# A change to a kernel

A Trainium2 kernel in raw Bass. Each change is traced through the code before it is run; then its result is given, and at the end why.

## The inputs

From the reference program:

~~~python
D_MODEL = 1024
BATCH = 1
SEQ = 1024
DEPTH = 1
DEC_BATCH = 8
DEC_SEQ = 8
PAST_LEN = 1024
PAGE_SIZE = 128
D_MIX = D_MODEL
H_DIFF = 4
QK_HEAD_DIM = D_MIX // 16
V_HEAD_DIM = 2 * QK_HEAD_DIM
DIFF_WIDTH = H_DIFF * V_HEAD_DIM
A_GROUPS = 4
A_WIDTH = D_MIX - DIFF_WIDTH
A_GROUP_DIM = A_WIDTH // A_GROUPS
CHUNK = 128
Q_COLS = H_DIFF * 2 * QK_HEAD_DIM
K_COLS = Q_COLS
V_COLS = DIFF_WIDTH
IN_COLS = Q_COLS + K_COLS + V_COLS + 2 * A_WIDTH
D_FF = 11 * D_MODEL // 4
CONV_W = 3
REL_BUCKETS = 32
REL_MAX_EXACT = REL_BUCKETS // 2
REL_MAX_DIST = 128
Q_BLOCK = 128
NORM_EPS = 1e-6
SUBLN_EPS = 1e-5
NEG_INF = -1e30
kernel_name = "hymba_diffattn_chunkmlp_convffn_step"
_drawn_inputs = setup_inputs
def setup_inputs(seed: int = 0) -> dict:
    key = jax.random.key(seed)
    ks = jax.random.split(key, 32)
    f = jnp.float32
    n_pages = PAST_LEN // PAGE_SIZE
    n_pool = (DEC_BATCH * n_pages * 5) // 4
    def nrm(k, shape, scale=1.0):
        return jax.random.normal(k, shape, f) * scale
    def gain(k, shape):
        return 1.0 + 0.05 * jax.random.normal(k, shape, f)
    page_table = jax.random.permutation(ks[5], n_pool)[:DEC_BATCH * n_pages]
    page_table = page_table.reshape(DEC_BATCH, n_pages).astype(jnp.int32)
    return {
        "x_prompt": nrm(ks[0], (BATCH, SEQ, D_MODEL)),
        "x_sample": nrm(ks[1], (DEC_BATCH, DEC_SEQ, D_MODEL)),
        "cache_k": nrm(ks[2], (DEPTH, n_pool, PAGE_SIZE, H_DIFF, 2 * QK_HEAD_DIM)),
        "cache_v": nrm(ks[3], (DEPTH, n_pool, PAGE_SIZE, H_DIFF, V_HEAD_DIM)),
        "state_conv": nrm(ks[4], (DEPTH, DEC_BATCH, CONV_W - 1, 2 * D_FF)),
        "page_table": page_table,
        "rel_bias": nrm(ks[6], (REL_BUCKETS, H_DIFF), 0.5),
        "norm_mix_pre": gain(ks[7], (DEPTH, D_MODEL)),
        "norm_mix_post": gain(ks[8], (DEPTH, D_MODEL)),
        "norm_ffn_pre": gain(ks[9], (DEPTH, D_MODEL)),
        "norm_ffn_post": gain(ks[10], (DEPTH, D_MODEL)),
        "w_in": nrm(ks[11], (DEPTH, D_MODEL, IN_COLS), D_MODEL ** -0.5),
        "lambda_q1": nrm(ks[12], (DEPTH, QK_HEAD_DIM), 0.1),
        "lambda_k1": nrm(ks[13], (DEPTH, QK_HEAD_DIM), 0.1),
        "lambda_q2": nrm(ks[14], (DEPTH, QK_HEAD_DIM), 0.1),
        "lambda_k2": nrm(ks[15], (DEPTH, QK_HEAD_DIM), 0.1),
        "subln_gain": gain(ks[16], (DEPTH, V_HEAD_DIM)),
        "sgu_ln_gain": gain(ks[17], (DEPTH, A_WIDTH)),
        "sgu_ln_bias": nrm(ks[18], (DEPTH, A_WIDTH), 0.02),
        "w_spatial": nrm(ks[19], (DEPTH, A_GROUPS, CHUNK, CHUNK), CHUNK ** -0.5),
        "b_spatial": 1.0 + nrm(ks[20], (DEPTH, A_GROUPS, CHUNK), 0.02),
        "w_out": nrm(ks[21], (DEPTH, D_MIX, D_MODEL), D_MIX ** -0.5),
        "w_up": nrm(ks[22], (DEPTH, D_MODEL, 2 * D_FF), D_MODEL ** -0.5),
        "conv_w": nrm(ks[23], (DEPTH, CONV_W, 2 * D_FF), CONV_W ** -0.5),
        "conv_b": nrm(ks[24], (DEPTH, 2 * D_FF), 0.02),
        "w_down": nrm(ks[25], (DEPTH, D_FF, D_MODEL), D_FF ** -0.5),
    }
def setup_inputs(seed=0):
    import zlib
    import numpy as np
    out = dict(_drawn_inputs(seed))
    spreads = {}
    factors = {'lambda_q2': 64.0,
     'sgu_ln_bias': 2.993,
     'b_spatial': 15.268,
     'conv_b': 3.468,
     'lambda_q1': 4.275,
     'subln_gain': 5.384}
    for name, (base, spread) in spreads.items():
        noise = np.random.default_rng([zlib.crc32(name.encode()), seed]).standard_normal(out[name].shape)
        drawn = base * np.exp(spread * noise) if base else spread * noise
        out[name] = __import__('jax').numpy.asarray(drawn.astype(out[name].dtype))
    for name, factor in factors.items():
        out[name] = (out[name] * factor).astype(out[name].dtype)
    return out
~~~

## The kernel

This version passes the check below. Parts that the changes do not touch are left out, as marked.

~~~python
import math
from contextlib import ExitStack
import numpy as np
import concourse.bass as bass
from concourse import mybir
ALU = mybir.AluOpType
ACT = mybir.ActivationFunctionType
AX = mybir.AxisListType
F32 = mybir.dt.float32
F32R = mybir.dt.float32r
I32 = mybir.dt.int32
P = 128
D = 1024
KD = D // P
SEQ = 1024
QB = SEQ // P
NB, DS = 8, 8
NS = NB * DS
NTOK = NS + SEQ
CW = 364
NPAD = 3 * CW
STEPS = SEQ // P + 1
H, DH, DV = 4, 64, 128
# ... lines 24 to 26 left out
AW = 512
# ... lines 28 to 34 left out
def rows(s):
    return P if s < STEPS - 1 else NS
def cols(s):
    return slice(NS + P * s, NS + P * (s + 1)) if s < STEPS - 1 else slice(0, NS)
def wide(s):
    return cols(s) if s < STEPS - 1 else slice(0, P)
# ... lines 41 to 72 left out
def _program(ctx, nc, x_prompt, x_sample, cache_k, cache_v, state_conv, page_table, rel_bias,
# ... lines 74 to 81 left out
    class Region:
        def __init__(self, start, end):
            self.at, self.end = start, end
        def put(self, name, shape, dt=F32):
            t = at(name, self.at, shape, dt)
            self.at += (int(np.prod(shape[1:])) * 4 + 31) // 32 * 32
            assert self.at <= self.end, (name, self.at, self.end)
            return t
# ... lines 90 to 151 left out
    R2 = proj.at
    v_all = at("v_all", R2 - STEPS * AW * 4, [P, STEPS, AW])
    GC = 256
# ... lines 155 to 221 left out
    x_res = prj.put("x_res", [P, 2, D])
    prj = Region(R1, R2 - STEPS * AW * 4)
    y_nrm = prj.put("y_nrm", [P, 2, D])
    x_mid = prj.put("x_mid", [P, 2, D])
    s_sq = at("s_sq", S_SQ, [P, 512])
    prj = Region(V1, BIAS + 4 * D)
    x2_nrm = prj.put("x2_nrm", [P, 2, D])
    junk2 = prj.put("junk2", [P, D])
    KEEP_STATES = prj.at
    st_nat = prj.put("st_nat", [P, 6, P])
    cw_nat = prj.put("cw_nat", [2 * JF, 4, P])
    wu_raw = prj.put("wu_raw", [P, 2, KD, P])
    conv_place = Region(prj.at, TOP)
# ... lines 235 to 253 stand in the diff
        return ctx.enter_context(nc.semaphore(name))
    dve_step, pool_step = sem("dve_step"), sem("pool_step")
# ... lines 256 to 266 left out
    xt_ready = sem("xt_ready")
    xt_hi_ready = sem("xt_hi_ready")
    xt_lo_ready = sem("xt_lo_ready")
# ... lines 270 to 322 left out
    GROUPS = [("va", 0), ("va", 1), ("u", 0), ("u", 1), ("k", 0), ("k", 1), ("q", 0), ("q", 1), ("v", 0), ("v", 1)]
# ... lines 324 to 329 stand in the diff
            jobs += [(kind, g, half, 0, s) for s in range(STEPS)]
# ... lines 331 to 342 left out
    bank_of = [4 + n % 4 if n < STEPS else n % 8 for n in range(len(jobs))]
# ... lines 344 to 359 left out
    OB = 4
# ... lines 361 to 415 left out
    ynrm_ready = sem("ynrm_ready")
    xmid_ready = sem("xmid_ready")
    xmid_stored = [sem(f"xmid_stored{i}") for i in range(2)]
# ... lines 419 to 428 left out
    wu_lo_ready = sem("wu_lo_ready")
# ... lines 430 to 437 left out
    h_ready = sem("h_ready")
    hs_ready = sem("hs_ready")
    silu_ready = sem("silu_ready")
# ... lines 441 to 446 stand in the diff
    ylast_stored = sem("ylast_stored")
# ... lines 448 to 475 left out
    FIRST_K = [5, 4, 3, 2, 1, 6, 7, 0]
# ... lines 477 to 488 stand in the diff
    YJ = 2 * STEPS
    block = ctx.enter_context(nc.Block())
    def iterations(eng, body):
        body(0, True, False)
        with eng.Fori(1, NIT - 1) as i:
            body(i, False, False)
        body(NIT - 1, False, True)
# ... lines 496 to 509 left out
    def load_w(sp, p):
        kind, half = GROUPS[p // 2]
        c0 = W_COL[kind] + GC * half
        src = w_in[0, 512 * (p % 2):512 * (p % 2 + 1), c0:c0 + GC].rearrange("(k p) c -> p k c", p=P)
        sp.dma_start(w_raw[:, p % 2], src).then_inc(w_loaded[p % 2], 16)
# ... lines 515 to 527 left out
    def _(sp):
# ... lines 529 to 618 left out
        for t in range(STEPS + 1):
# ... lines 620 to 633 left out
            if t >= 1:
                sp.wait_ge(xmid_ready, t)
                sp.dma_start(y_out[TILES[t - 1]], x_mid[0:rows(t - 1), (t - 1) % 2, :]).then_inc(xmid_stored[(t - 1) % 2], 16)
# ... lines 637 to 640 left out
        sp.wait_ge(xt_lo_ready, 2 * STEPS + 2 * STEPS)
        for i in range(2):
            sp.wait_ge(xmid_stored[i], 16 * ((STEPS + 1 - i) // 2))
        sp.dma_start(gain[:], norm_ffn_post[0:1, :].to_broadcast([P, D])).then_inc(gain_loaded, 16)
        def load_ffn(i, first, last):
            for t in range(2 if first else 0, 4):
                sp.wait_ge(wu_lo_ready, 4 * i + t - 1)
                c0 = (t % 2) * FF + P * (t // 2) + 2 * P * i
                src = w_up[0, :, bass.ds(c0, P)].rearrange("(k p) c -> p k c", p=P)
                sp.dma_start(wu_raw[:, t % 2], src).then_inc(w_loaded[t % 2], 16)
            for e in range(2):
                if not first:
                    sp.wait_ge(wd_lo_ready, 2 * i + e - 1)
                sp.dma_start(wd_raw[:, e, :], w_down[0, bass.ds(2 * P * i + P * e, P), :]).then_inc(wd_loaded[e], 16)
        iterations(sp, load_ffn)
        def store_states(j, q):
            sp.wait_ge(st_taken, 2 + j + 1)
            n = min(8, 2 * JF - 8 * q)
# ... lines 659 to 664 stand in the diff
            store_states(4 + j, q)
        sp.wait_ge(st_taken, 2 + 7)
# ... lines 667 to 671 left out
    def _(act):
        def take_job(n):
            kind, g, half, f, c = jobs[n]
            act.wait_ge(job_ready, n + 1)
            if kind == "va":
                nc.scalar.activation(va[0:rows(c), c, GC * half:GC * half + GC], PS[0:rows(c), bank_of[n], 0:GC],
# ... lines 678 to 684 left out
            else:
                if c >= 2:
                    act.wait_ge(krow_stored[c % 2], 16 * (c // 2))
                nc.scalar.copy(k_rows[0:rows(c), c % 2, :], PS[0:rows(c), bank_of[n], :]).then_inc(act_took, 1)
                act.wait_ge(act_took, took[n][1])
                act.dma_start(k_out[c], k_rows[0:rows(c), c % 2, :]).then_inc(krow_stored[c % 2], 16)
        def xt_hi(s):
            for h in range(2):
                act.wait_ge(xt_ready, 2 * s + h + 1)
                src = PS[:, (2 * s + h) % 4, :].rearrange("p (k t) -> p k t", k=4)[:, :, 0:rows(s)]
# ... lines 695 to 728 left out
        for n, (kind, g, half, f, c) in enumerate(jobs):
# ... lines 730 to 740 left out
        def take_keys(n):
# ... lines 742 to 745 left out
            src = PS[:, ring_bank("key", n), :].rearrange("p (h t) -> p h t", h=H)
            nc.scalar.copy(kt[:, u % 2, :, P * p:P * p + P], src).then_inc(kt_ready[0], 1)
        def exponent(i, m):
# ... lines 749 to 754 left out
            dst = prob0[:, i % 2, 0:w] if m == 0 else prob1[:, 0:w]
# ... lines 756 to 861 left out
        split_place(0, slice(0, 4))
# ... lines 863 to 872 left out
        split_place(1)
        split_ahead(2)
# ... lines 875 to 883 stand in the diff
            r, j = rows(t), Y_BANK[t % 2]
            if t + 2 < STEPS:
# ... lines 886 to 891 stand in the diff
            if t >= 1:
                act.wait_ge(ssq_ready, STEPS + t)
            nc.scalar.activation(junk2[0:r, :], PS[0:r, j:j + 2, :].rearrange("p a b -> p (a b)"), ACT.Square,
# ... lines 895 to 909 stand in the diff
                n = 4 * i + t + ahead
# ... lines 911 to 913 left out
                nc.scalar.copy(wu_hi[:, (t + ahead) % 2], wu_raw[:, (t + ahead) % 2]).then_inc(wu_hi_ready, 1)
            if first:
# ... lines 916 to 918 left out
            for t in range(3 if last else 4):
# ... lines 920 to 924 left out
                nc.scalar.copy(h[:].rearrange("p (c t) -> p c t", c=3), PS[:, 3 * half:3 * half + 3, 0:CW]).then_inc(h_ready, 1)
                nc.scalar.copy(hsw[:, half, e, :, 2:], PS[:, 3 * half, 0:NS].rearrange("p (b q) -> p b q", b=NB)).then_inc(hs_ready, 1)
                if not first or t >= 2:
                    act.wait_ge(prod_ready if half == 0 else g_lo_ready, 2 * i + e)
                act.wait_ge(h_ready, 4 * i + t + 1)
                if half == 0 and (not first or t >= 2):
                    act.wait_ge(silu_ready, 2 * i + e)
                tap, bias = cwi[:, 2, half, e:e + 1], cwi[:, 3, half, e:e + 1]
                nc.scalar.activation(conv[:, half, :], h[:, 0:NTOK], ACT.Identity, bias=bias, scale=tap).then_inc(conv_ready, 1)
                if not (last and t >= 2):
                    split(t, 2)
                if half == 0:
                    act.wait_ge(tap_ready, 4 * i + t + 1)
                    nc.scalar.activation(conv[:, 0, :], conv[:, 0, :], ACT.Silu).then_inc(silu_ready, 1)
                else:
# ... lines 940 to 946 stand in the diff
                            nc.scalar.copy(wd_hi[:, k, :], wd_raw[:, k, :]).then_inc(wd_hi_ready, 1)
        iterations(act, ffn_act)
        def last_up(c):
# ... lines 950 to 956 stand in the diff
            act.wait_ge(h_ready, 4 * NIT + c)
            nc.scalar.activation(conv[:, 1, KEPT[c]], h_sb[1][:, KEPT[c]], ACT.Identity, bias=cwi[:, 3, 1, 1:2],
                                 scale=cwi[:, 2, 1, 1:2]).then_inc(conv_ready, 1)
        def last_hi(c):
# ... lines 961 to 967 stand in the diff
        last_up(0)
        last_up(1)
        last_hi(0)
# ... lines 971 to 979 stand in the diff
                act.wait_ge(ssq_ready, 2 * STEPS + t)
            nc.scalar.activation(conv[0:r, 0, 0:D], y_acc[0:r, s, :], ACT.Square, accum_out=ssq[0:r, s:s + 1]).then_inc(ssq_ready, 1)
        for j, q in enumerate(STATES_LAST):
            n = min(8, 2 * JF - 8 * q)
            act.wait_ge(st_turned, 2 + 6)
            nc.scalar.copy(st_nat[0:16 * n, q, :], PS[0:16 * n, 2, P * j:P * j + P]).then_inc(st_taken, 1)
        act.wait_ge(st_turned, 2 + 7)
        nc.scalar.copy(cw_nat[:, 0:2, :], PS[0:2 * JF, 3, 0:2 * P].rearrange("p (r c) -> p r c", r=2)).then_inc(st_taken, 1)
        for half in range(2):
            act.wait_ge(fout_ready, half + 1)
            act.dma_start(y_out[STEPS - 2][:, 512 * half:512 * half + 512],
                          y_acc[:, STEPS - 2, 512 * half:512 * half + 512]).then_inc(ylast_stored, 16)
    @block.gpsimd
    def _(pool):
# ... lines 994 to 1000 left out
        for a in (act_hi, act_lo):
            nc.gpsimd.memset(a[:, :, NTOK:].bitcast(F32), 0.0).then_inc(pad_zero, 1)
        pool.wait_ge(const_ready, 3)
        nc.gpsimd.tensor_copy(identr[:], ident[:]).then_inc(const_ready, 1)
        def root(src, dst, i, n, scale, eps, done_sem):
            nc.gpsimd.tensor_scalar(mean_sq[0:n, i:i + 1], src, scale, eps, ALU.mult, ALU.add).then_inc(pool_step, 1)
            own_step(pool, pool_step)
            nc.gpsimd.tensor_tensor(dst, mean_sq[0:n, i:i + 1], neg_half[0:n], ALU.pow).then_inc(done_sem, 1)
# ... lines 1009 to 1048 left out
        def root2(src, mean, dst, t, src_sem, n, done_sem):
# ... lines 1050 to 1053 left out
            nc.gpsimd.tensor_tensor(dst[0:r, c], mean[0:r, c], neg_half[0:r], ALU.pow).then_inc(done_sem, 1)
# ... lines 1055 to 1062 left out
        pool.wait_ge(xt_lo_ready, 2 * STEPS + 2 * STEPS)
        for i in range(2):
            pool.wait_ge(xmid_stored[i], 16 * ((STEPS + 1 - i) // 2))
        nc.gpsimd.memset(y_acc[:], 0.0).then_inc(yacc_zero, 1)
# ... lines 1067 to 1081 left out
        iterations(pool, ffn_pool)
        pool.wait_ge(tap_ready, 4 * NIT + 2)
# ... lines 1084 to 1093 stand in the diff
            pool.wait_ge(ssq_ready, 2 * STEPS + t + 1)
            nc.gpsimd.tensor_scalar(mean_sq[0:r, c], ssq[0:r, c], 1.0 / D, EPS, ALU.mult, ALU.add).then_inc(pool_step, 1)
# ... lines 1096 to 1099 left out
    def _(dve):
# ... lines 1101 to 1106 left out
        def lam_tables():
# ... lines 1108 to 1112 left out
            nc.vector.tensor_reduce(lam_sum, lam_prod[:], AX.X, ALU.add).then_inc(lam_step, 1)
# ... lines 1114 to 1116 left out
        def xt_lo(s):
            for h in range(2):
                src = PS[:, (2 * s + h) % 4, :].rearrange("p (k t) -> p k t", k=4)[:, :, 0:rows(s)]
                dve.wait_ge(xt_hi_ready, 2 * s + h + 1)
                nc.vector.tensor_tensor(act_lo[:, 4 * h:4 * h + 4, cols(s)], src,
                                        act_hi[:, 4 * h:4 * h + 4, cols(s)].bitcast(F32),
                                        ALU.subtract).then_inc(xt_lo_ready, 1)
# ... lines 1124 to 1164 left out
        for n, (kind, g, half, f, c) in enumerate(jobs):
# ... lines 1166 to 1177 left out
            if kind in ("q", "k"):
                w = KEPT[c].stop - KEPT[c].start
                dst = (qT if kind == "q" else kT)[:, 2 * half + f, KEPT[c]]
# ... lines 1181 to 1233 left out
        def take_keys(n):
# ... lines 1235 to 1238 left out
            src = PS[:, ring_bank("key", n), :].rearrange("p (h t) -> p h t", h=H)
            nc.vector.tensor_copy(kt[:, u % 2, :, P * p:P * p + P], src).then_inc(kt_ready[1], 1)
        def place_queries():
            dve.wait_ge(qp_zero, 1)
            dve.wait_ge(sqk_ready, 2)
            for b2 in range(2):
                for m in range(2):
                    d = slice(DH * m, DH * m + DH)
                    dst = qp[d].rearrange("p (r b) h c -> p r b h c", b=2)[:, :, b2, :, 16 * b2 + DS * m:16 * b2 + DS * m + DS]
                    src = sq[d].rearrange("p h (r b q) -> p r b h q", b=2, q=DS)[:, :, b2]
# ... lines 1249 to 1369 left out
        take_rows(NB // 2 - 1)
        dve.wait_ge(gain_loaded, 48)
# ... lines 1372 to 1382 stand in the diff
            r, j = rows(t), Y_BANK[t % 2]
# ... lines 1384 to 1392 stand in the diff
            dve.wait_ge(ynrm_ready, t + 1)
            dve.wait_ge(xres_loaded[t % 2], 16 * (t // 2 + 1))
            if t >= 2:
                dve.wait_ge(xmid_stored[t % 2], 16 * (t // 2))
                dve.wait_ge(nrm_ready, STEPS + t - 1)
            nc.vector.tensor_tensor(x_mid[0:r, t % 2, :], y_nrm[0:r, t % 2, :], x_res[0:r, t % 2, :], ALU.add).then_inc(xmid_ready, 1)
# ... lines 1399 to 1406 left out
            if t == 2:
                for g in range(2):
                    dve.wait_ge(oturn_ready, g + 1)
                    src = PS[:, 1 + g, :].rearrange("p (b h c) -> p h b c", b=4, h=H)[:, :, :, 0:DS]
                    dst = res[:, 0:H, 4 * DS * g:4 * DS * g + 4 * DS].rearrange("p h (b q) -> p h b q", b=4)
# ... lines 1412 to 1419 stand in the diff
            n = min(32, 2 * JF - 32 * b)
            nc.vector.tensor_copy(stT[:, 32 * b:32 * b + n], PS[:, 6 + b, 0:16 * n].rearrange("p (j b r) -> p j b r", b=NB, r=2)).then_inc(st_taken, 1)
        dve.wait_ge(cw_turned, 1)
# ... lines 1423 to 1432 stand in the diff
                if t == 1:
                    for _, n in zip(range(most), adds):
                        add_down(YJ * i - YJ, n)
            def split(t, ahead):
                dve.wait_ge(wu_hi_ready, 4 * i + t + ahead + 1)
                q = (t + ahead) % 2
                nc.vector.tensor_tensor(wu_lo[:, q], wu_raw[:, q], wu_hi[:, q].bitcast(F32), ALU.subtract).then_inc(wu_lo_ready, 1)
            for t in range(3 if last else 4):
                e, half = t // 2, t % 2
                u = 4 * i + t
                h = h_sb[half]
# ... lines 1444 to 1446 left out
                nc.vector.scalar_tensor_tensor(conv[:, half, NS + 1:], h[:, NS:NTOK - 1], w1, conv[:, half, NS + 1:],
                                               ALU.mult, ALU.add).then_inc(tap1_ready, 1)
                some_adds(t, 2)
                nc.vector.tensor_copy(cpw[:, half, e, :], h[:, NTOK - 2:NTOK]).then_inc(tap1_ready, 1)
                dve.wait_ge(hs_ready, u + 1)
                smp_c = conv[:, half, 0:NS].rearrange("p (b q) -> p b q", b=NB)
                nc.vector.scalar_tensor_tensor(smp_c, hsw[:, half, e, :, 1:DS + 1], w1, smp_c, ALU.mult, ALU.add).then_inc(tap1_ready, 1)
                dve.wait_ge(tap1_ready, 3 * u + 3)
                nc.vector.scalar_tensor_tensor(smp_c, hsw[:, half, e, :, 0:DS], w0, smp_c, ALU.mult, ALU.add).then_inc(stap_ready, 1)
                some_adds(t, 1)
                dve.wait_ge(stap_ready, u + 1)
                nc.vector.scalar_tensor_tensor(conv[:, half, NS + 2:], h[:, NS:NTOK - 2], w0, conv[:, half, NS + 2:],
                                               ALU.mult, ALU.add).then_inc(tap_ready, 1)
# ... lines 1460 to 1463 left out
                if half == 1:
                    dve.wait_ge(silu_ready, 2 * i + e + 1)
                    dve.wait_ge(tap_ready, u + 1)
# ... lines 1467 to 1473 stand in the diff
                            nc.vector.tensor_tensor(wd_lo[:, k, :], wd_raw[:, k, :], wd_hi[:, k, :].bitcast(F32), ALU.subtract).then_inc(wd_lo_ready, 1)
        dve.wait_ge(xt_lo_ready, 2 * STEPS + 2 * STEPS)
        dve.wait_ge(st_taken, 2)
        dve.wait_ge(cw_taken, 1)
        for bank in (6, 7):
            nc.vector.memset(PS[:, bank, :], 0.0).then_inc(ybank_free, 1)
        dve.wait_ge(yacc_zero, 1)
        iterations(dve, ffn_dve)
        def last_taps(c):
            w1, w0 = cwi[:, 1, 1, 1:2], cwi[:, 0, 1, 1:2]
            n, m = KEPT[c].start, KEPT[c].stop
            h, g = h_sb[1], conv[:, 1, :]
            done = 3 * (4 * NIT - 1)
            dve.wait_ge(conv_ready, 4 * NIT + c)
            a = max(n, NS + 1)
            nc.vector.scalar_tensor_tensor(g[:, a:m], h[:, a - 1:m - 1], w1, g[:, a:m], ALU.mult, ALU.add).then_inc(tap1_ready, 1)
            if c == 0:
                dve.wait_ge(hs_ready, 4 * NIT)
                smp_c = g[:, 0:NS].rearrange("p (b q) -> p b q", b=NB)
                nc.vector.scalar_tensor_tensor(smp_c, hsw[:, 1, 1, :, 1:DS + 1], w1, smp_c, ALU.mult, ALU.add).then_inc(tap1_ready, 1)
            if c == 2:
                nc.vector.tensor_copy(cpw[:, 1, 1, :], h[:, NTOK - 2:NTOK]).then_inc(tap1_ready, 1)
            dve.wait_ge(tap1_ready, done + (2, 3, 5)[c])
            if c == 0:
                nc.vector.scalar_tensor_tensor(smp_c, hsw[:, 1, 1, :, 0:DS], w0, smp_c, ALU.mult, ALU.add).then_inc(stap_ready, 1)
            a = max(n, NS + 2)
            nc.vector.scalar_tensor_tensor(g[:, a:m], h[:, a - 2:m - 2], w0, g[:, a:m], ALU.mult, ALU.add).then_inc(tap_ready, 1)
        def last_prod(c):
            dve.wait_ge(silu_ready, 2 * NIT)
            dve.wait_ge(stap_ready, 4 * NIT)
            dve.wait_ge(tap_ready, 4 * NIT + c)
# ... lines 1505 to 1511 stand in the diff
        last_lo(0)
# ... lines 1513 to 1515 left out
        last_prod(2)
# ... lines 1517 to 1538 stand in the diff
            cs = slice(512 * half, 512 * half + 512)
            final_norm(STEPS - 1, cs)
            dve.wait_ge(ynrm_ready, 2 * STEPS + half)
            nc.vector.tensor_tensor(y_acc[:, STEPS - 2, cs], y_acc[:, STEPS - 2, cs], x_last[:, cs], ALU.add).then_inc(fout_ready, 1)
    @block.tensor
    def _(pe):
# ... lines 1545 to 1550 left out
        def project(n):
# ... lines 1552 to 1559 left out
            if kind == "krow":
                if c == 0:
                    pe.wait_ge(dve_took, last_k_took)
                for h in range(H):
                    mm = nc.tensor.transpose(PS[0:rows(c), bank_of[n], P * h:P * h + P], kT[:, h, cols(c)], ident[:])
            elif kind == "gate":
# ... lines 1566 to 1568 left out
                r, w = rows(c), wsT if c < STEPS - 1 else wbT
                for a in range(AG):
                    mm = nc.tensor.matmul(PS[:, bank_of[n], P * a:P * a + r], va[0:r, c, P * a:P * a + P], w[:, a, :],
                                          start=True, stop=True)
            else:
                if kind in ("va", "v"):
                    out, stat, mov = PS[:, bank_of[n], 0:GC], wide(c), slice(0, GC)
# ... lines 1576 to 1583 stand in the diff
                        pe.wait_ge(w_lo_ready, 2)
                    mm = nc.tensor.matmul(out, lhs, rhs, start=(i == 0), stop=(i == len(pairs) - 1))
# ... lines 1586 to 1588 left out
        for s in range(STEPS):
            pe.wait_ge(nrm_ready, s + 1)
            for h in range(2):
                j = 2 * s + h
                if j >= 4:
                    pe.wait_ge(xt_lo_ready, j - 3)
# ... lines 1595 to 1599 left out
            if s == 0:
                pe.wait_ge(xt_lo_ready, 2)
                project(0)
            if s >= 2:
                pe.wait_ge(xt_lo_ready, 2 * s)
                project(s - 1)
        pe.wait_ge(gate_loaded, 16 * (4 + NB))
        pe.wait_ge(xt_lo_ready, 2 * STEPS - 2)
# ... lines 1608 to 1611 left out
        pe.wait_ge(xt_lo_ready, 2 * STEPS)
# ... lines 1613 to 1619 left out
        def scores(i):
# ... lines 1621 to 1634 left out
            parts = [(0, min(edge, w))] + [(edge, w)] * (w > edge)
# ... lines 1636 to 1670 left out
        def turn_out(g):
# ... lines 1672 to 1677 left out
            first = min(width(OB * g), width(OB * g + OB - 1))
# ... lines 1679 to 1763 left out
        def turn_x2(t):
            pe.wait_ge(nrm_ready, STEPS + t + 1)
            if t == 0:
# ... lines 1767 to 1778 stand in the diff
        def out_products(t, k, first, last):
            for half in range(2):
                for j, (a, w) in enumerate(((act_hi, wo_hi[:, k]), (act_hi, wo_lo[k]), (act_lo, wo_hi[:, k]))):
                    mm = nc.tensor.matmul(PS[:, Y_BANK[t % 2] + half, :], a[:, k, wide(TILES[t])], w[:, 512 * half:512 * half + 512],
                                          start=(first and j == 0), stop=(last and j == 2))
            return mm
        for t in range(STEPS):
            if t >= 1:
                pe.wait_ge(act_ready, t + 2)
            if t >= 2:
                pe.wait_ge(ynrm_ready, t - 1)
            for j, k in enumerate(FIRST_K if t == 0 else range(KD)):
                if t == 0:
                    pe.wait_ge(wo_lo_ready, WO_SPLIT.index(k) + 1)
                    pe.wait_ge(act_ready, 1 if j < 2 else 2)
                if t == 0 and j == KD - 1:
# ... lines 1795 to 1800 stand in the diff
                smp_weigh(NB - 2)
                smp_weigh(NB - 1)
            if t == 2:
                turn_rows(0)
# ... lines 1805 to 1811 stand in the diff
            n = min(8, 2 * JF - 8 * q)
            mm = nc.tensor.transpose(PS[:, 6 + q // 4, P * (q % 4):P * (q % 4) + 16 * n], st_nat[0:16 * n, q, :], ident[0:16 * n, 0:16 * n])
# ... lines 1814 to 1817 left out
            mm = nc.tensor.transpose(PS[:, 7, CW_AT + 2 * JF * w:CW_AT + 2 * JF * (w + 1)], cw_nat[:, w, :], ident[0:2 * JF, 0:2 * JF])
        mm.then_inc(cw_turned, 1)
# ... lines 1820 to 1834 stand in the diff
                half = t % 2
                if t == 2 and not first:
                    down_share(i - 1)
                if first and t == 1:
                    pe.wait_ge(st_taken, 2)
                    pe.wait_ge(cw_taken, 1)
                pe.wait_ge(wu_lo_ready, 4 * i + t + 1)
                if not first or t >= 2:
                    pe.wait_ge(h_ready, 4 * i + t - 1)
                    pe.wait_ge(hs_ready, 4 * i + t - 1)
                if last and t == 3:
                    pe.wait_ge(cs_kept, 4 * (NIT - 1))
# ... lines 1847 to 1853 stand in the diff
                mm.then_inc(up_ready, 1)
        def turn_states(q, bank, j):
# ... lines 1856 to 1875 stand in the diff
            if t == 2:
                pe.wait_ge(hs_ready, 4 * NIT)
            if t == 3:
                pe.wait_ge(h_ready, 4 * NIT + 2)
# ... lines 1880 to 1888 stand in the diff
        pe.wait_ge(ybank_free, YJ * (NIT - 1) + 2 + 2 * STEPS - 4)
        for j, q in enumerate(STATES_LAST):
# ... lines 1891 to 1898 left out
_OUTS = [(1, SEQ, D), (NB, DS, D), (1, 1, SEQ, H, 2 * DH), (1, 1, SEQ, H, DV), (1, 1, 2, 2 * FF),
         (1, NB, DS, H, 2 * DH), (1, NB, DS, H, DV), (1, NB, 2, 2 * FF), (1, NB, DS, AW)]
# ... lines 1901 to 1918 left out
~~~

## The check

Each version is built for the chip and then run in the instruction-level simulator with its race detector on. The run must end, and the outputs must be finite and agree with the reference within bounds. A version can fail by a data race, a semaphore race, a deadlock, NaN or inf, wrong values, a read of memory that it has not written, or a refusal by the build. The simulator fills memory that was never written with NaN and refuses most reads of bytes that still belong to an earlier tile.

## Change 1, to the kernel above

~~~diff
--- before.py
+++ after.py
@@ -235,19 +235,21 @@
     ffn = Region(R0, KEEP_STATES)
     y_acc = ffn.put("y_acc", [P, STEPS, D])
     wd_raw = ffn.put("wd_raw", [P, 2, D])
-    wd_hi = ffn.put("wd_hi", [P, 2, D], F32R)
-    wd_lo = ffn.put("wd_lo", [P, 2, D], F32R)
-    wu_hi = ffn.put("wu_hi", [P, 2, KD, P], F32R)
-    wu_lo = ffn.put("wu_lo", [P, 2, KD, P], F32R)
     stT = ffn.put("stT", [P, 48, NB, 2])
     cpT = ffn.put("cpT", [P, 2 * JF, 2])
     cw = ffn.put("cw", [P, 4, 2, JF])
     cwi = ffn.put("cwi", [P, 4, 2, 2])
     hsw = ffn.put("hsw", [P, 2, 2, NB, 2 + DS])
     cpw = ffn.put("cpw", [P, 2, 2, 2])
+    WU_AT = R2 - STEPS * AW * 4
+    ffn = Region(WU_AT, KEEP_STATES)
+    wu_hi = ffn.put("wu_hi", [P, 2, KD, P], F32R)
+    wu_lo = ffn.put("wu_lo", [P, 2, KD, P], F32R)
+    wd_hi = ffn.put("wd_hi", [P, 2, D], F32R)
+    wd_lo = ffn.put("wd_lo", [P, 2, D], F32R)
     h_sb = [ffn.put("h_gate", [P, NPAD]), at("h_up", SCRATCH, [P, NPAD])]
-    g_hi = ffn.put("g_hi", [P, 2, NTOK], F32R)
-    g_lo = ffn.put("g_lo", [P, 2, NTOK], F32R)
+    g_hi = ffn.put("g_hi", [P, 2, NS + NTOK], F32R)
+    g_lo = ffn.put("g_lo", [P, 2, SEQ], F32R)
     conv = conv_place.put("conv", [P, 2, NTOK])
     PS = ctx.enter_context(nc.psum_tensor("PS", [P, 8, 512], F32))
     def sem(name):
@@ -324,6 +326,8 @@
     W_COL = {"va": AC, "u": UC, "k": KC, "q": QC, "v": VC}
     CHUNKS = [slice(CW * c, CW * (c + 1)) for c in range(3)]
     KEPT = [slice(CW * c, min(CW * (c + 1), NTOK)) for c in range(3)]
+    def kept(c):
+        return KEPT[c].stop - KEPT[c].start
     jobs = []
     for g, (kind, half) in enumerate(GROUPS):
         if kind in ("va", "v"):
@@ -441,6 +445,10 @@
     prod_ready = sem("prod_ready")
     g_hi_ready = sem("g_hi_ready")
     g_lo_ready = sem("g_lo_ready")
+    gs_lo_ready = sem("gs_lo_ready")
+    fold_loaded = sem("fold_loaded")
+    fold_ready = sem("fold_ready")
+    wo_used = sem("wo_used")
     down_ready = sem("down_ready")
     ybank_free = sem("ybank_free")
     xlast_loaded = sem("xlast_loaded")
@@ -477,12 +485,17 @@
     def ring_bank(kind, n):
         return 4 + ring.index((kind, n)) % 2
     Y_BANK = [4, 6]
-    TURN_BANK = [0, 3, 1, 2]
+    def turn_bank(t, h):
+        if t == STEPS - 2:
+            return 4 + h
+        return [0, 3, 1, 2][(2 * t + h) % 4]
     CW_AT = 192
     LAST_TILES = [STEPS - 1] + list(range(STEPS - 1))
     LAST_BANK = [0, 6, 2, 4]
     STATES_FIRST, STATES_LAST = (0, 1, 3, 4), (2, 5)
+    NORM_POS = [1, 2, 3, 0, 4, 5, 6, 7, 8]
     x_last = wd_raw[:, 0, :]
+    y_fold = wd_raw[0:NS, 1, :]
     def last_chunk(s):
         return (wide(s).stop - 1) // CW
     NIT = JF // 2
@@ -659,6 +672,8 @@
             sp.dma_start(state_rows(conv_sample, q, n), st_nat[0:16 * n, q, :]).then_inc(cs_stored, 16)
         sp.wait_ge(wd_lo_ready, 2 * NIT)
         sp.dma_start(x_last, y_out[STEPS - 2]).then_inc(xlast_loaded, 16)
+        sp.wait_ge(ybank_free, YJ * (NIT - 1) + 2 + 2)
+        sp.dma_start(y_fold, y_acc[NS:P, STEPS - 1, :]).then_inc(fold_loaded, 16)
         for j, q in enumerate(STATES_FIRST):
             store_states(j, q)
         for j, q in enumerate(STATES_LAST):
@@ -875,9 +890,10 @@
         def x2_hi(t):
             for h in range(2):
                 act.wait_ge(xt_ready, 2 * STEPS + 2 * t + h + 1)
-                src = PS[:, TURN_BANK[(2 * t + h) % 4], :].rearrange("p (k t) -> p k t", k=4)[:, :, 0:rows(t)]
+                src = PS[:, turn_bank(t, h), :].rearrange("p (k t) -> p k t", k=4)[:, :, 0:rows(t)]
                 nc.scalar.copy(act_hi[:, 4 * h:4 * h + 4, cols(TILES[t])], src).then_inc(xt_hi_ready, 1)
         def wu_hi_first(half):
+            act.wait_ge(wo_used, 1)
             act.wait_ge(w_loaded[half], UP_BASE + 16)
             nc.scalar.copy(wu_hi[:, half], wu_raw[:, half]).then_inc(wu_hi_ready, 1)
         for t in range(STEPS):
@@ -886,6 +902,9 @@
                 split_place(t + 2)
             if t + 3 < STEPS:
                 split_ahead(t + 3)
+            if t == STEPS - 1:
+                wu_hi_first(0)
+                wu_hi_first(1)
             act.wait_ge(y_ready, t + 1)
             if t == 0:
                 act.wait_ge(pv_ready, NB)
@@ -895,15 +914,13 @@
                                  accum_out=ssq2[0:r, t:t + 1]).then_inc(yssq_ready, 1)
             if t == STEPS - 1:
                 x2_hi(t - 2)
-                x2_hi(t - 1)
-                wu_hi_first(0)
             act.wait_ge(xmid_ready, t + 1)
             act.wait_ge(yssq_ready, t + 1)
             nc.scalar.activation(junk2[0:r, :], x_mid[0:r, t % 2, :], ACT.Square,
                                  accum_out=ssq3[0:r, t:t + 1]).then_inc(ssq_ready, 1)
             if 2 <= t < STEPS - 1:
                 x2_hi(t - 2)
-        wu_hi_first(1)
+        x2_hi(STEPS - 2)
         x2_hi(STEPS - 1)
         def ffn_act(i, first, last):
             def split(t, ahead):
@@ -940,7 +957,7 @@
                     act.wait_ge(prod_ready, 2 * i + e + 1)
                     if not first:
                         act.wait_ge(down_ready, YJ * i)
-                    nc.scalar.copy(g_hi[:, e, :], conv[:, 1, :]).then_inc(g_hi_ready, 1)
+                    nc.scalar.copy(g_hi[:, e, NS:], conv[:, 1, :]).then_inc(g_hi_ready, 1)
                     if t == 1:
                         for k in range(2):
                             act.wait_ge(wd_loaded[k], 16 * i + 16)
@@ -950,7 +967,7 @@
             act.wait_ge(up_ready, 4 * NIT + c)
             if c == 0:
                 act.wait_ge(tap_ready, 4 * NIT - 2)
-            nc.scalar.copy(h_sb[1][:, CHUNKS[c]], PS[:, 3 + c, 0:CW]).then_inc(h_ready, 1)
+            nc.scalar.copy(h_sb[1][:, KEPT[c]], PS[:, 3 + c, 0:kept(c)]).then_inc(h_ready, 1)
             if c == 0:
                 nc.scalar.copy(hsw[:, 1, 1, :, 2:], PS[:, 3, 0:NS].rearrange("p (b q) -> p b q", b=NB)).then_inc(hs_ready, 1)
                 act.wait_ge(g_lo_ready, 2 * NIT - 1)
@@ -961,7 +978,7 @@
             act.wait_ge(prod_ready, 2 * NIT + c)
             if c == 0:
                 act.wait_ge(down_ready, YJ * (NIT - 1))
-            nc.scalar.copy(g_hi[:, 1, KEPT[c]], conv[:, 1, KEPT[c]]).then_inc(g_hi_ready, 1)
+            nc.scalar.copy(g_hi[:, 1, NS + KEPT[c].start:NS + KEPT[c].stop], conv[:, 1, KEPT[c]]).then_inc(g_hi_ready, 1)
         for j, q in enumerate(STATES_FIRST):
             act.wait_ge(st_turned, 2 + 4)
             nc.scalar.copy(st_nat[:, q, :], PS[:, 6, P * j:P * j + P]).then_inc(st_taken, 1)
@@ -971,9 +988,12 @@
         last_up(2)
         last_hi(1)
         last_hi(2)
-        for t, s in enumerate(LAST_TILES):
+        for t, pos in enumerate(NORM_POS):
+            s = LAST_TILES[pos]
             r = rows(s)
-            act.wait_ge(ybank_free, YJ * (NIT - 1) + 2 * t + 4)
+            act.wait_ge(ybank_free, YJ * (NIT - 1) + 2 * pos + 4)
+            if pos == 0:
+                act.wait_ge(fold_ready, 1)
             if t == 0:
                 act.wait_ge(prod_ready, 2 * NIT + 2)
             if t >= 1:
@@ -1084,10 +1104,11 @@
         pool.wait_ge(hs_ready, 4 * NIT)
         keep_states(NIT - 1)
         def add_out(t):
-            s = LAST_TILES[t]
+            s = LAST_TILES[NORM_POS[t]]
             pool.wait_ge(ynrm_ready, STEPS + t + 1)
             pool.dma_start(y_out[s], y_acc[0:rows(s), s, :], accum_op=ALU.add).then_inc(y_stored, 16)
-        for t, s in enumerate(LAST_TILES):
+        for t, pos in enumerate(NORM_POS):
+            s = LAST_TILES[pos]
             if t >= 2:
                 add_out(t - 2)
             r, c = rows(s), slice(s, s + 1)
@@ -1372,11 +1393,12 @@
         def x2_lo(t):
             for h in range(2):
                 dve.wait_ge(xt_hi_ready, 2 * STEPS + 2 * t + h + 1)
-                src = PS[:, TURN_BANK[(2 * t + h) % 4], :].rearrange("p (k t) -> p k t", k=4)[:, :, 0:rows(t)]
+                src = PS[:, turn_bank(t, h), :].rearrange("p (k t) -> p k t", k=4)[:, :, 0:rows(t)]
                 dst = cols(TILES[t])
                 nc.vector.tensor_tensor(act_lo[:, 4 * h:4 * h + 4, dst], src, act_hi[:, 4 * h:4 * h + 4, dst].bitcast(F32),
                                         ALU.subtract).then_inc(xt_lo_ready, 1)
         def wu_lo_first(half):
+            dve.wait_ge(wo_used, 2)
             dve.wait_ge(wu_hi_ready, half + 1)
             nc.vector.tensor_tensor(wu_lo[:, half], wu_raw[:, half], wu_hi[:, half].bitcast(F32), ALU.subtract).then_inc(wu_lo_ready, 1)
         for t in range(STEPS):
@@ -1384,9 +1406,9 @@
             if t + 3 < STEPS:
                 split_rest(t + 3)
             if t == STEPS - 1:
+                wu_lo_first(0)
+                wu_lo_first(1)
                 x2_lo(t - 2)
-                x2_lo(t - 1)
-                wu_lo_first(0)
             dve.wait_ge(yrstd_ready, t + 1)
             nc.vector.scalar_tensor_tensor(y_nrm[0:r, t % 2, :], PS[0:r, j:j + 2, :].rearrange("p a b -> p (a b)"),
                                            rstd2[0:r, t:t + 1], gain_post[0:r, :], ALU.mult, ALU.mult).then_inc(ynrm_ready, 1)
@@ -1412,8 +1434,10 @@
                     nc.vector.tensor_scalar(dst, src, gain_col, None, ALU.mult).then_inc(sout_ready, 1)
             if 2 <= t < STEPS - 1:
                 x2_lo(t - 2)
-        wu_lo_first(1)
+        x2_lo(STEPS - 2)
         x2_lo(STEPS - 1)
+        for i in range(2):
+            dve.wait_ge(xmid_stored[i], 16 * ((STEPS + 1 - i) // 2))
         dve.wait_ge(cw_turned, 1)
         for b in range(2):
             dve.wait_ge(st_turned, b + 1)
@@ -1423,10 +1447,9 @@
         nc.vector.tensor_copy(cw[:], PS[:, 7, CW_AT:CW_AT + 8 * JF].rearrange("p (w a j) -> p w a j", w=4, a=2)).then_inc(cw_taken, 1)
         def add_down(base, n):
             t, half = n // 2, n % 2
-            r = rows(t)
             dve.wait_ge(down_ready, base + n + 1)
-            dst = y_acc[0:r, t, 512 * half:512 * half + 512]
-            nc.vector.tensor_tensor(dst, dst, PS[0:r, 6 + half, :], ALU.add).then_inc(ybank_free, 1)
+            dst = y_acc[:, t, 512 * half:512 * half + 512]
+            nc.vector.tensor_tensor(dst, dst, PS[:, 6 + half, :], ALU.add).then_inc(ybank_free, 1)
         def ffn_dve(i, first, last):
             adds = iter(range(0 if first else YJ))
             def some_adds(t, most):
@@ -1467,7 +1490,8 @@
                     nc.vector.tensor_tensor(conv[:, 1, :], conv[:, 0, :], conv[:, 1, :], ALU.mult).then_inc(prod_ready, 1)
                     some_adds(t, YJ)
                     dve.wait_ge(g_hi_ready, 2 * i + e + 1)
-                    nc.vector.tensor_tensor(g_lo[:, e, :], conv[:, 1, :], g_hi[:, e, :].bitcast(F32), ALU.subtract).then_inc(g_lo_ready, 1)
+                    nc.vector.tensor_tensor(g_hi[:, e, 0:NS], conv[:, 1, 0:NS], g_hi[:, e, NS:2 * NS].bitcast(F32), ALU.subtract).then_inc(gs_lo_ready, 1)
+                    nc.vector.tensor_tensor(g_lo[:, e, :], conv[:, 1, NS:], g_hi[:, e, 2 * NS:].bitcast(F32), ALU.subtract).then_inc(g_lo_ready, 1)
                     if t == 1:
                         for k in range(2):
                             dve.wait_ge(wd_hi_ready, 2 * i + k + 1)
@@ -1505,7 +1529,10 @@
             nc.vector.tensor_tensor(conv[:, 1, KEPT[c]], conv[:, 0, KEPT[c]], conv[:, 1, KEPT[c]], ALU.mult).then_inc(prod_ready, 1)
         def last_lo(c):
             dve.wait_ge(g_hi_ready, 2 * NIT + c)
-            nc.vector.tensor_tensor(g_lo[:, 1, KEPT[c]], conv[:, 1, KEPT[c]], g_hi[:, 1, KEPT[c]].bitcast(F32), ALU.subtract).then_inc(g_lo_ready, 1)
+            if c == 0:
+                nc.vector.tensor_tensor(g_hi[:, 1, 0:NS], conv[:, 1, 0:NS], g_hi[:, 1, NS:2 * NS].bitcast(F32), ALU.subtract).then_inc(gs_lo_ready, 1)
+            n, m = max(KEPT[c].start, NS), KEPT[c].stop
+            nc.vector.tensor_tensor(g_lo[:, 1, n - NS:m - NS], conv[:, 1, n:m], g_hi[:, 1, n + NS:m + NS].bitcast(F32), ALU.subtract).then_inc(g_lo_ready, 1)
         last_taps(0)
         last_prod(0)
         last_taps(1)
@@ -1517,22 +1544,30 @@
         last_lo(2)
         dve.wait_ge(gain_loaded, 64)
         def last_add(t, half):
-            s = LAST_TILES[t]
-            r, n = rows(s), 2 * t + half
+            s, n = LAST_TILES[t], 2 * t + half
             dve.wait_ge(down_ready, YJ * (NIT - 1) + n + 1)
-            dst = y_acc[0:r, s, 512 * half:512 * half + 512]
-            nc.vector.tensor_tensor(dst, dst, PS[0:r, LAST_BANK[t % 4] + half, :], ALU.add).then_inc(ybank_free, 1)
+            dst = y_acc[:, s, 512 * half:512 * half + 512]
+            nc.vector.tensor_tensor(dst, dst, PS[:, LAST_BANK[t % 4] + half, :], ALU.add).then_inc(ybank_free, 1)
+        def fold_sample():
+            dve.wait_ge(fold_loaded, 16)
+            dve.wait_ge(ybank_free, YJ * (NIT - 1) + 2 + 2)
+            dst = y_acc[0:NS, STEPS - 1, :]
+            nc.vector.tensor_tensor(dst, dst, y_fold, ALU.add).then_inc(fold_ready, 1)
         def final_norm(t, cs=slice(0, D)):
-            s = LAST_TILES[t]
+            s = LAST_TILES[NORM_POS[t]]
             r = rows(s)
             dve.wait_ge(rstd_ready, 2 * STEPS + t + 1)
             nc.vector.scalar_tensor_tensor(y_acc[0:r, s, cs], y_acc[0:r, s, cs], rstd[0:r, s:s + 1], gain[0:r, cs],
                                            ALU.mult, ALU.mult).then_inc(ynrm_ready, 1)
         for t in range(STEPS):
             last_add(t, 0)
-            if t >= 2:
+            if 3 <= t <= 6:
+                final_norm(t - 3)
+            if t >= 6:
                 final_norm(t - 2)
             last_add(t, 1)
+            if t == 2:
+                fold_sample()
         final_norm(STEPS - 2)
         dve.wait_ge(xlast_loaded, 16)
         for half in range(2):
@@ -1576,8 +1611,8 @@
                     pairs = [(a[:, k, stat], w[:, g % 2, k, :]) for k in range(KD)
                              for a, w in ((act_hi, w_hi), (act_hi, w_lo), (act_lo, w_hi))]
                 else:
-                    out = PS[:, bank_of[n], 0:CW]
-                    pairs = [(w[:, g % 2, k, P * f:P * f + P], a[:, k, CHUNKS[c]]) for k in range(KD)
+                    out = PS[:, bank_of[n], 0:kept(c)]
+                    pairs = [(w[:, g % 2, k, P * f:P * f + P], a[:, k, KEPT[c]]) for k in range(KD)
                              for w, a in ((w_hi, act_hi), (w_hi, act_lo), (w_lo, act_hi))]
                 for i, (lhs, rhs) in enumerate(pairs):
                     if n == 0 and i == len(pairs) // 2:
@@ -1767,12 +1802,14 @@
                 pe.wait_ge(ot_taken, NSTEP // OB)
             if t == 1:
                 pe.wait_ge(sout_ready, 2)
+            if t == STEPS - 2:
+                pe.wait_ge(ynrm_ready, STEPS)
             for h in range(2):
                 j = 2 * t + h
                 if j >= 4:
                     pe.wait_ge(xt_lo_ready, 2 * STEPS + j - 3)
                 for k in range(4):
-                    mm = nc.tensor.transpose(PS[:, TURN_BANK[j % 4], P * k:P * k + rows(t)],
+                    mm = nc.tensor.transpose(PS[:, turn_bank(t, h), P * k:P * k + rows(t)],
                                              x2_nrm[0:rows(t), t % 2, P * (4 * h + k):P * (4 * h + k + 1)],
                                              ident[0:rows(t), 0:rows(t)])
                 mm.then_inc(xt_ready, 1)
@@ -1795,6 +1832,8 @@
                     pe.wait_ge(onrm_ready, NSTEP - 1)
                     smp_turn(NB // 2 - 1)
                 mm = out_products(t, k, j == 0, j == KD - 1)
+                if t == STEPS - 1 and k in (1, 3):
+                    mm.then_inc(wo_used, 1)
             mm.then_inc(y_ready, 1)
             if t == 0:
                 turn_out(NSTEP // OB - 1)
@@ -1805,7 +1844,6 @@
                 turn_rows(1)
             if t >= 2:
                 turn_x2(t - 2)
-        turn_x2(STEPS - 2)
         pe.wait_ge(ynrm_ready, STEPS - 1)
         pe.wait_ge(st_loaded, 16 * 6)
         for q in range(6):
@@ -1820,15 +1858,19 @@
         def up_chunk(half, c):
             parts = [(a, b, k) for k in range(KD) for a, b in ((wu_hi, act_hi), (wu_hi, act_lo), (wu_lo, act_hi))]
             for j, (a, b, k) in enumerate(parts):
-                mm = nc.tensor.matmul(PS[:, 3 * half + c, 0:CW], a[:, half, k, :], b[:, k, CHUNKS[c]],
+                mm = nc.tensor.matmul(PS[:, 3 * half + c, 0:kept(c)], a[:, half, k, :], b[:, k, KEPT[c]],
                                       start=(j == 0), stop=(j == len(parts) - 1))
             return mm
         pe.wait_ge(wu_lo_ready, 1)
         pe.wait_ge(pad_zero, 3)
-        pe.wait_ge(xt_lo_ready, 2 * STEPS + 2 * (STEPS - 1))
-        for c in (1, 2):
-            up_chunk(0, c)
+        pe.wait_ge(xt_lo_ready, 2 * STEPS + 2 * (STEPS - 3))
+        up_chunk(0, 1)
+        turn_x2(STEPS - 2)
+        up_chunk(0, 2)
         turn_x2(STEPS - 1)
+        pe.wait_ge(wu_lo_ready, 2)
+        pe.wait_ge(xt_lo_ready, 2 * STEPS + 2 * STEPS - 2)
+        up_chunk(1, 1)
         pe.wait_ge(xt_lo_ready, 2 * STEPS + 2 * STEPS)
         def ffn_pe(i, first, last):
             for t in range(4):
@@ -1847,7 +1889,7 @@
                     pe.wait_ge(ybank_free, YJ * (NIT - 1) + 2)
                     for j, q in enumerate(STATES_FIRST):
                         turn_states(q, 6, j)
-                for c in range(1 if first and t == 0 else 3):
+                for c in (0,) if first and t == 0 else (0, 2) if first and t == 1 else range(3):
                     mm = up_chunk(half, c)
                     if last and t == 3 and c < 2:
                         mm.then_inc(up_ready, 1)
@@ -1856,20 +1898,29 @@
             n = min(8, 2 * JF - 8 * q)
             nc.tensor.transpose(PS[0:16 * n, bank, P * j:P * j + P],
                                 stT[:, 8 * q:8 * q + n].rearrange("p j b r -> p (j b r)"), ident[:]).then_inc(st_turned, 1)
+        def down_parts(s):
+            if s == STEPS - 1:
+                return [(g_hi[:, e, 0:2 * NS], w, e) for e in range(2) for w in (wd_hi, wd_lo)]
+            t = slice(2 * NS + P * s, 2 * NS + P * s + P)
+            return [(g, w, e) for e in range(2)
+                    for g, w in ((g_hi[:, e, t], wd_hi), (g_hi[:, e, t], wd_lo), (g_lo[:, e, P * s:P * s + P], wd_hi))]
         def down_share(i):
             pe.wait_ge(g_lo_ready, 2 * i + 2)
+            pe.wait_ge(gs_lo_ready, 2 * i + 2)
             pe.wait_ge(wd_lo_ready, 2 * i + 2)
             for n in range(YJ):
                 t, half = n // 2, n % 2
                 pe.wait_ge(ybank_free, YJ * i + n + 1)
-                parts = [(g, w, e) for e in range(2) for g, w in ((g_hi, wd_hi), (g_hi, wd_lo), (g_lo, wd_hi))]
+                parts = down_parts(t)
                 for j, (g, w, e) in enumerate(parts):
-                    mm = nc.tensor.matmul(PS[:, 6 + half, :], g[:, e, wide(t)], w[:, e, 512 * half:512 * half + 512],
+                    mm = nc.tensor.matmul(PS[:, 6 + half, :], g, w[:, e, 512 * half:512 * half + 512],
                                           start=(j == 0), stop=(j == len(parts) - 1))
                 mm.then_inc(down_ready, 1)
         iterations(pe, ffn_pe)
         pe.wait_ge(wd_lo_ready, 2 * NIT)
         for t, s in enumerate(LAST_TILES):
+            if t == 0:
+                pe.wait_ge(gs_lo_ready, 2 * NIT)
             pe.wait_ge(g_lo_ready, 2 * NIT + last_chunk(s))
             if t == 1:
                 pe.wait_ge(st_taken, 2 + 4)
@@ -1880,9 +1931,9 @@
             for half in range(2):
                 if t >= 4:
                     pe.wait_ge(ybank_free, YJ * (NIT - 1) + 2 + 2 * (t - 4) + half + 1)
-                parts = [(g, w, e) for e in range(2) for g, w in ((g_hi, wd_hi), (g_hi, wd_lo), (g_lo, wd_hi))]
+                parts = down_parts(s)
                 for j, (g, w, e) in enumerate(parts):
-                    mm = nc.tensor.matmul(PS[:, LAST_BANK[t % 4] + half, :], g[:, e, wide(s)], w[:, e, 512 * half:512 * half + 512],
+                    mm = nc.tensor.matmul(PS[:, LAST_BANK[t % 4] + half, :], g, w[:, e, 512 * half:512 * half + 512],
                                           start=(j == 0), stop=(j == len(parts) - 1))
                 mm.then_inc(down_ready, 1)
         pe.wait_ge(cs_kept, 4 * NIT)
~~~

### Trace

1. Hunks in order.
- Layout: `wu_hi`, `wu_lo`, `wd_hi`, `wd_lo`, `h_gate`, `g_hi`, `g_lo` move to a region at `WU_AT`; `stT` to `cpw` move down behind `wd_raw`; `g_hi` becomes 1152 columns, `g_lo` 1024.
- `kept(c)`; semaphores `gs_lo_ready`, `fold_loaded`, `fold_ready`, `wo_used`.
- `turn_bank` (tile 7 to banks 4 and 5), `NORM_POS`, `y_fold` on `wd_raw[0:64, 1]`.
- SP: fold DMA.
- ACT: `wu_hi_first` and `x2_hi` moved, `g_hi` offset NS, last copies use KEPT, norm order.
- Pool: norm order.
- DVE: `wu_lo_first` and `x2_lo` moved, new `xmid_stored` waits, full-row adds, `gs_lo`, fold, final order.
- PE: KEPT widths, turn order, `wo_used`, early `up_chunk(1, 1)`, `down_parts`.

2. Layout sizes. The first region holds y_acc 36864 + wd_raw 8192 + stT 3072 + cpT 352 + cw 704 + cwi 64 + hsw 1280 + cpw 32 = 50560 bytes. The second holds 4 x 8192 + 4384 + 9216 + 8192 = 54560. The sum, 105120, equals the old single region. The assertion bounds each only by `KEEP_STATES`, so whether R0 + 50560 stays below `WU_AT` rests on left-out lines.
If the second region builds, `WU_AT` + 54560 <= `KEEP_STATES` = V1 + 12288, so V1 is at least `WU_AT` + 42272. `x2_nrm` and `junk2` thus lie above all of wu and wd, and the early wu writes cannot strike them.

3. Do the early wu writes strike live wo data? `act.wait_ge(wo_used, 1)` precedes `wu_hi`, and `dve.wait_ge(wo_used, 2)` precedes `wu_lo`. PE signals at t=8 after k=1 and k=3, with k running 0..7. Two k of 4096 bytes are 8192, exactly the size of `wu_hi`; the next two match `wu_lo`. The placement of wo is left out, but the protocol fits it. Matmuls complete in order (the Trainium skill, TensorE page), so the k=1 signal covers k=0.

4. Deadlock at t=8? PE's products need `act_ready` 10 and `ynrm_ready` 7, both from earlier turns. ACT does wu_hi twice, then waits `y_ready` 9. DVE does wu_lo twice, then x2_lo(6), fed by turn_x2(6) and x2_hi(6), which ACT runs before `xmid_ready` 9. The chain runs forward. The one doubt is `w_loaded[1]`, now awaited before `xmid_ready` 9 rather than after: the SP lines issuing that load are left out.

5. Turn banks. turn_x2(5) used banks 1, 2; turn_x2(6) 0, 3; turn_x2(7) 4, 5; turn_x2(8) 0, 3.
- `up_chunk(0, 1)` in bank 1 and `up_chunk(0, 2)` in bank 2 follow `xt_lo_ready` 18 + 12 = 30, so x2_lo(5) has read both.
- Banks 4, 5 last held y for t=8; `pe.wait_ge(ynrm_ready, STEPS)` is 9, after DVE's read, itself after ACT's square.
- turn_x2(8) waits 31 and 32, covering x2_lo(6).
- `up_chunk(1, 1)` in bank 4 waits 34, covering x2_lo(7).

6. Are the columns ready? Chunks 1 and 2 span columns 364..1087, tiles 2 to 7, six tiles, and the wait of 30 is six turns. That holds if the first six entries of `TILES` are those tiles; the definition is left out. The count of exactly six speaks for such an order (7 down to 0, for example). `up_chunk(1, 1)` waits for eight turns.

7. First iteration counts. t=0 runs c=0, t=1 runs c=0 and 2: banks 0, 3 and 5, after `xt_lo_ready` 36. `mm.then_inc(up_ready, 1)` still fires once for each t.

8. KEPT width: kept(2) = 360, yet the steady ACT copy reads `PS[:, 3 * half:3 * half + 3, 0:CW]`, including columns 360..363 of banks 2 and 5. Are they unwritten? turn_x2(5) filled bank 2 over 512 columns and turn_x2(7) filled bank 5. The PSUM page says `first_mm` clears bits and leaves unwritten data readable. The values are finite and land in h columns 1088..1091, which printed taps (up to NTOK) never read.
For projections, printed q/k readers use width w of KEPT. The u reader is left out; if it read CW columns, bank tails could matter.

9. New `stT` position. stT and its neighbours can now lie on `x_mid`; DVE waits `xmid_stored` 80 and 64 before writing stT and cw. Those are five and four stores, the same totals SP and Pool use. ACT writes hsw after `up_ready`; its order against the x_mid stores rests on the left-out lines under `if first:`, where a `cw_taken` wait would supply it.

10. Sample down product. `g_hi[:, e, 0:NS]` = conv - `g_hi[:, e, NS:2 * NS]`, the low part; NS..127 is the high part. Stationary 128 columns gives rows 0..63 low and 64..127 high, times wd_hi and wd_lo. The sum of the halves contains the old three products plus low x low, so values hold. Prompt tile s reads `g_hi` at 128 + 128s, up to 1152, and `g_lo` at 128s, up to 1024: both in bounds. The y_acc memset covers all rows.

11. Order on g_hi. ACT waits `down_ready` YJ * i before rewriting, and DVE's gs_lo waits ACT's `g_hi_ready`, so the old reads are done. `gs_lo_ready` gives 2 per iteration; at the last, 20 + 1 + 1 = 22 = 2 * NIT, matching both PE waits. conv is reused after `g_lo_ready`, incremented by the instruction behind gs_lo on a strict FIFO engine with a drain. `last_lo` gives g_lo ranges 0..300, 300..664, 664..1024: complete.

12. Fold. SP waits `ybank_free` 180 + 4: two memsets, 180 adds, two position-0 adds. `wd_raw[1]` was last read before `wd_lo_ready` 22, which SP waited for. DVE folds at t=2 after `fold_loaded`; both SBUF inputs start at partition 0. Nothing SP needs before the DMA depends on the fold, so no cycle. Rows 64..127 of that tile are not rewritten afterwards.

13. Norm order. ACT positions 1, 2, 3, 0, 4..8 wait for 2 * pos + 4, plus `fold_ready` for pos 0. DVE runs norm 0 at t=3, 1 at 4, 2 at 5, 3 and 4 at 6, 5 at 7, 6 at 8, then 7. Each has its adds issued earlier: norm 4 is position 4, added at t=4. Thus no self-wait. `ynrm_ready` reaches 17 after norm 7 and the halves give 18 and 19, matching `2 * STEPS + half` for the first. Pool's `add_out` uses the same mapping, and position 8 remains tile 7.

14. Weighing. No printed line yields a certain fault. The left-out risks are the R0 to `WU_AT` space, the load of `w_loaded[1]`, and hsw against the x_mid stores (a race). The riskiest new access is `wu_hi` over old wo bytes, closed by `act.wait_ge(wo_used, 1)`. The forecast is a pass, with a data race the most likely alternative.

Verdict before the run: it passes the check (chance of passing: 73 in 100).

### Result

The version passed the check. It also gave the right result on a Trainium2 chip.

## Why change 1 passed

A near version failed with a data race:

~~~text
PsumBankConflict: PSUM bank conflict (core 0): Activation READ(PS) and the earlier PE WRITE(PS) both use PSUM bank 1, partitions 0-31, and nothing orders them: the earlier instruction is PE instruction #3687 and engine Activation is only synchronized with PE instructions through #3668.
Prior Instruction I-10038 :  PE Matmult out=[dt.float32@PS_set+512:[[4096, 128], [1, 364]]] in=[dt.float32r@act_lo_50_set+1456:[[8736, 128], [1, 364]], dt.float32r@wu_hi_149_set+128:[[2048, 128], [1, 128]]] start_tensor_calc=False stop_tensor_calc=False tile_size=(128, 128) tile_position=(0, 0) 
[cut]
~~~

From that version to this one (the hunks that bear on the fault; 4 others are left out):

~~~diff
--- before.py
+++ after.py
@@ -486,5 +486,8 @@
         return 4 + ring.index((kind, n)) % 2
     Y_BANK = [4, 6]
-    TURN_BANK = [0, 3, 1, 2]
+    def turn_bank(t, h):
+        if t == STEPS - 2:
+            return 4 + h
+        return [0, 3, 1, 2][(2 * t + h) % 4]
     CW_AT = 192
     LAST_TILES = [STEPS - 1] + list(range(STEPS - 1))
@@ -888,5 +891,5 @@
             for h in range(2):
                 act.wait_ge(xt_ready, 2 * STEPS + 2 * t + h + 1)
-                src = PS[:, TURN_BANK[(2 * t + h) % 4], :].rearrange("p (k t) -> p k t", k=4)[:, :, 0:rows(t)]
+                src = PS[:, turn_bank(t, h), :].rearrange("p (k t) -> p k t", k=4)[:, :, 0:rows(t)]
                 nc.scalar.copy(act_hi[:, 4 * h:4 * h + 4, cols(TILES[t])], src).then_inc(xt_hi_ready, 1)
         def wu_hi_first(half):
@@ -912,5 +915,4 @@
             if t == STEPS - 1:
                 x2_hi(t - 2)
-                x2_hi(t - 1)
             act.wait_ge(xmid_ready, t + 1)
             act.wait_ge(yssq_ready, t + 1)
@@ -919,4 +921,5 @@
             if 2 <= t < STEPS - 1:
                 x2_hi(t - 2)
+        x2_hi(STEPS - 2)
         x2_hi(STEPS - 1)
         def ffn_act(i, first, last):
@@ -1800,4 +1803,6 @@
             if t == 1:
                 pe.wait_ge(sout_ready, 2)
+            if t == STEPS - 2:
+                pe.wait_ge(ynrm_ready, STEPS)
             for h in range(2):
                 j = 2 * t + h
@@ -1805,5 +1810,5 @@
                     pe.wait_ge(xt_lo_ready, 2 * STEPS + j - 3)
                 for k in range(4):
-                    mm = nc.tensor.transpose(PS[:, TURN_BANK[j % 4], P * k:P * k + rows(t)],
+                    mm = nc.tensor.transpose(PS[:, turn_bank(t, h), P * k:P * k + rows(t)],
                                              x2_nrm[0:rows(t), t % 2, P * (4 * h + k):P * (4 * h + k + 1)],
                                              ident[0:rows(t), 0:rows(t)])
@@ -1840,5 +1845,4 @@
             if t >= 2:
                 turn_x2(t - 2)
-        turn_x2(STEPS - 2)
         pe.wait_ge(ynrm_ready, STEPS - 1)
         pe.wait_ge(st_loaded, 16 * 6)
@@ -1861,7 +1865,11 @@
         pe.wait_ge(pad_zero, 3)
         pe.wait_ge(xt_lo_ready, 2 * STEPS + 2 * (STEPS - 3))
-        for c in (1, 2):
-            up_chunk(0, c)
+        up_chunk(0, 1)
+        turn_x2(STEPS - 2)
+        up_chunk(0, 2)
         turn_x2(STEPS - 1)
+        pe.wait_ge(wu_lo_ready, 2)
+        pe.wait_ge(xt_lo_ready, 2 * STEPS + 2 * STEPS - 2)
+        up_chunk(1, 1)
         pe.wait_ge(xt_lo_ready, 2 * STEPS + 2 * STEPS)
         def ffn_pe(i, first, last):
~~~

The easiest place to break was the PSUM bank under `up_chunk(0, 1)`. It writes bank 1 while x2 transposes are still being taken out, after only `pe.wait_ge(xt_lo_ready, 2 * STEPS + 2 * (STEPS - 3))`, which is 30, the end of `x2_lo(5)`.

In the near version `TURN_BANK[(2 * t + h) % 4]` puts tile 7 in banks 1 and 2, and `turn_x2(STEPS - 2)` stands before those chunks. Its own waits are 29 and 30, so 30 proves nothing about tile 7's readers. The message names an Activation read and a PE Matmult at `PS_set+512`, width 364, moving `act_lo` and using `wu_hi`: `up_chunk(0, 1)`. The Activation read is the first half of `x2_hi(t - 1)`, tile 7 in bank 1: its earlier bank 1 reader, `x2_hi(5)`, is covered by 30, and #3668 lies 19 before #3687, which fits the four transposes of that tile's second half, six of `st_nat`, four of `cw_nat` and the first five matmuls of the chunk.

Here `return 4 + h` sends tile 7 to banks 4 and 5, issued after `up_chunk(0, 1)`. Banks 1 and 2 then last held tile 5. The new wait on `ynrm_ready` 9 frees banks 4 and 5 from the last y product, and 34 holds `up_chunk(1, 1)` until `x2_lo(7)`. The bank rule is the message's; the PSUM page of the Trainium skill also has two engines collide on one bank and quadrant.

The trace in hindsight. The forecast was right, and step 5 decided it: tile 5 last in banks 1 and 2, tile 7 in 4 and 5, with waits 30, 9 and 34 recounted correctly. Step 14 ranked `wu_hi` over old wo bytes as riskiest, whereas the near run failed on bank 1, already closed in step 5. Steps 2, 3, 4, 6, 8 and 9 rested partly on left-out lines: space below `WU_AT`, the wo placement, the load behind `w_loaded[1]`, the `TILES` order, the u reader and hsw against x_mid. The pass settles these for the build and the simulator; the chip run shows a right result there, not every ordering.

To carry over. When a matmul is moved ahead of the last transposes, list which tile last used its PSUM bank and check that the semaphore count waited on covers that tile's last reader, not just an earlier tile's.
